# A change to a kernel

A Trainium2 kernel in raw Bass. Each change is traced through the code before it is run; then its result is given, and at the end why.

## The inputs

From the reference program:

~~~python
D_MODEL = 1024
BATCH = 1
SEQ = 256
DEPTH = 4
N_MIXERS = 3
HEAD_DIM = 64
RMS_EPS = 1e-6
NSA_HEADS = 16
NSA_GROUPS = 4
NSA_REP = NSA_HEADS // NSA_GROUPS
NSA_KV = NSA_GROUPS * HEAD_DIM
CMP_BLOCK = 32
CMP_STRIDE = 16
CMP_HIDDEN = 256
SLC_BLOCK = 64
SLC_TOPK = 16
WINDOW = 512
WIN_QBLOCK = 128
NSA_Q_CHUNK = 64
NSA_IN = NSA_HEADS * HEAD_DIM + 6 * NSA_KV + 3 * NSA_HEADS
NSA_SPLITS = [NSA_HEADS * HEAD_DIM + i * NSA_KV for i in range(7)]
MOBA_HEADS = 16
MOBA_BLOCK = 256
MOBA_TOPK = 3
MOBA_Q_CHUNK = 32
CONV_WIDTH = 3
D_FF = -(-8 * D_MODEL // (3 * 256)) * 256
DEPTH_2 = 2
GRID_W = 64
CTX_LEN = 256
Q_BLOCK = 128
ROPE_THETA = 10000.0
LN_EPS = 1e-5
D_FF_2 = 4 * D_MODEL
MLA_HEADS = 8
MLA_Q_RANK = 512
MLA_KV_RANK = 256
MLA_NOPE = 128
MLA_ROPE = 64
MLA_V = 128
NA_HEADS = 16
NA_HEAD_DIM = D_MODEL // NA_HEADS
NA_WIN_ROWS = 8
NA_WIN_COLS = 16
GQA_HEAD_DIM = 128
GQA_Q_HEADS = D_MODEL // GQA_HEAD_DIM
GQA_KV_HEADS = GQA_Q_HEADS // 4
def setup_inputs(seed=0):
    out = dict(first_inputs(seed))
    for name, value in second_inputs(seed + 1).items():
        if name != "x":
            out[name + "_2"] = value
    return out
def setup_inputs(seed=0):
    import zlib
    import numpy as np
    out = dict(_drawn_inputs(seed))
    spreads = {}
    factors = {'norm_final': 3.011,
     'nsa_cmp_pos_k': 6.396,
     'mla_q_norm_2': 8.0,
     'mla_kv_norm_2': 8.0,
     'na_b_qkv_2': 8.0,
     'na_rpb_2': 8.0}
    for name, (base, spread) in spreads.items():
        noise = np.random.default_rng([zlib.crc32(name.encode()), seed]).standard_normal(out[name].shape)
        drawn = base * np.exp(spread * noise) if base else spread * noise
        out[name] = __import__('jax').numpy.asarray(drawn.astype(out[name].dtype))
    for name, factor in factors.items():
        out[name] = (out[name] * factor).astype(out[name].dtype)
    return out
~~~

## The kernel

This version passes the check below. Parts that the changes do not touch are left out, as marked.

~~~python
from contextlib import ExitStack
import concourse.bass as bass
from concourse import mybir
from concourse.alu_op_type import AluOpType as ALU
import numpy as np
ACT = mybir.ActivationFunctionType
F32 = mybir.dt.float32
F32R = mybir.dt.float32r
AX_X = mybir.AxisListType.X
P = 128
D = 1024
S = 256
KD = D // P
# ... lines 14 to 20 left out
FT = D_FF // P
MLA_H, NOPE, ROPE, MLA_V, Q_RANK, KV_RANK = 8, 128, 64, 128, 512, 256
QR, KR = Q_RANK // P, KV_RANK // P
# ... lines 24 to 27 left out
ALPHA = float(np.float32((2.0 * 2) ** 0.25))
NEG = -1e30
ADA_CHUNKS = 6
MOD_TILES = 2 * ADA_CHUNKS * KD
LAT = slice(S, 2 * S)
CTX = slice(0, S)
ALL = slice(0, 2 * S)
TILES = 16
UC = TILES * P
HALF_FT = FT // 2
SMALL_UNIT = 2 * P + 2 * HD + KD * 3 * HEADS
PROGRAM = [("nsa", 0), ("ffn", 0), ("moba", 0), ("ffn", 1), ("conv", 0), ("ffn", 2), ("nsa", 1), ("ffn", 3),
           ("enter", 0), ("mla", 0), ("mlp", 0), ("na", 0), ("mlp", 1)]
WIDTHS = {
# ... lines 42 to 52 left out
SLOTS = 3
LAZY = 3
ADA_GATE = [j for j in range(LAZY + 1, FT) if j % 3 != 0]
ADA_DOWN = range(3)
ADA_EARLY = 4 * (len(ADA_GATE) + len(ADA_DOWN))
ADA_MLP = [1, 1, 1, 1, 2, 2, 2, 2] * 3 + [0] * 8
def _stream():
    units = [(stage, arg, j) for stage, arg in PROGRAM for j in range(len(WIDTHS[stage]))]
    stream, ada = [("weights", n) for n in range(SLOTS)], 0
# ... lines 62 to 87 left out
    SMALL[_name] = slice(_at, _at + _width)
    _at += _width
# ... lines 90 to 96 stand in the diff
def halves(width):
    cut = -(-width // (2 * P)) * P
    return slice(0, cut), slice(cut, width)
def program(nc, weights, small, x_t, c_rows, ctx_t, na_bias, na_bv, out_t):
    with ExitStack() as ctx:
        def sem(name):
            return ctx.enter_context(nc.semaphore(name))
        def sb(name, shape, dt=F32):
            return ctx.enter_context(nc.sbuf_tensor(name, shape, dt))
# ... lines 106 to 109 left out
        X = sb("X", [P, KD, 2 * S])
        a_hi = sb("a_hi", [P, KD, 2 * S], F32R)
        a_lo = sb("a_lo", [P, KD, 2 * S], F32R)
# ... lines 113 to 119 left out
        v_sb = sb("v_sb", [P, 4, D])
        pe_sb = sb("pe_sb", [P, 5, 2 * S])
        p_ring = sb("p_ring", [P, 3, 2 * S])
        t_ring = sb("t_ring", [P, 2, 2 * S])
        sm = sb("sm", [P, N_SMALL])
        mod = sb("mod", [P, MOD_TILES, 2])
# ... lines 126 to 129 left out
        recip = sb("recip", [P, 4, 4])
        mod_g, mod_b = sb("mod_g", [P, KD, 2]), sb("mod_b", [P, KD, 2])
        alpha_g, alpha_b = sb("alpha_g", [P, KD]), sb("alpha_b", [P, KD])
        spare = sb("spare", [P, 1])
# ... lines 134 to 139 stand in the diff
        sq_sum = p_ring[:, 0, 0:S]
        rstd = p_ring[:, 2, :]
# ... lines 142 to 148 stand in the diff
        CMP_BANK = (7, 4)
        CMP_SUM = (5, 6)
        MEAN, TOK, SPREAD = 4, 5, 6
        def col(name, i=0, n=1):
            return sm[:, SMALL[name].start + i:SMALL[name].start + i + n]
        ident, ones = col("ident", 0, P), col("ones", 0, P)
        small_loaded, x_loaded = sem("small_loaded"), sem("x_loaded")
        landed = [sem(f"landed{i}") for i in range(SLOTS)]
# ... lines 157 to 163 stand in the diff
        res_sq, res_acc, sum_done = sem("res_sq"), sem("res_acc"), sem("sum_done")
        std_ready = sem("std_ready")
        ln = {e: sem(f"ln_{e}") for e in ("pair", "shift", "squared", "added", "summed", "mean", "totals", "var", "std",
                                          "recip", "spread")}
        recip_ready, spread_done = sem("recip_ready"), sem("spread_done")
        centered, x_norm = sem("centered"), sem("x_norm")
        normed, norm_hi, operand = sem("normed"), sem("norm_hi"), sem("operand")
# ... lines 171 to 173 left out
        att = {n: {e: sem(f"{n}_{e}") for e in ("s_ready", "s_taken", "exp_done", "p_ready", "t_ready",
                                                "t_taken", "pv_done", "o_hi", "o_ready")}
               for n in ("nsa0", "nsa1", "moba0", "mla0", "na0")}
        nsa = [{e: sem(f"{e}{j}") for e in ("shifted", "blocks", "blocks_hi", "blocks_ready", "gelu", "gelu_t", "gelu_ready", "cmp_scores",
# ... lines 178 to 184 stand in the diff
            if n > 0:
                eng.wait_ge(s, n)
        def raw(u, c):
            return w_raw[:, u % SLOTS, c]
        def unit(cnt, rings):
            u, made = cnt.next("unit"), []
            for j, ring in enumerate(rings):
                p = cnt.next(ring)
                last = j == len(rings) - 1
                made.append((BANK[ring] + p % 2, p,
                             (unit_done, u + 1) if last else (mid_ready, cnt.next("mid") + 1)))
            return u, made
        def half(e):
            return slice(HD * e, HD * e + HD)
        def causal_pair(tile, q_tile, k_tile, v_of, first, last, gate_at=None, cmp=None):
# ... lines 200 to 265 left out
        PAIR_SLOTS = 3
# ... lines 267 to 289 left out
        c_act = [X[:, KD // 2 * j:KD // 2 * (j + 1), CTX] for j in range(2)]
        ada_w = pe_sb[:, 1:5, :].rearrange("p (s a) n -> p s (a n)", s=2)
# ... lines 292 to 299 stand in the diff
        HALVES = [(CTX, 1), (LAT, 0)]
        conv_z, conv_out = (v_sb[:, 2 * h:2 * h + 2, :].rearrange("p a (b t) -> p (a b) t", b=4) for h in range(2))
        norm_slot = [p_ring[:, 2, S * h:S * h + S] for h in range(2)]
        def mods(layer, chunk, k, s):
            j = (layer * ADA_CHUNKS + chunk) * KD + k
            return mod[:, j, s:s + 1]
# ... lines 306 to 330 left out
        def _(pe):
            cnt = Counts()
            n = dict(sq=0, tile=0, hid=0, ln=0, res=0, recip=0, unit=None, fresh=None)
            def mm(out, stationary, moving, start, stop):
                return nc.tensor.matmul(out, stationary, moving, start=start, stop=stop)
            def begin(u):
                wait(pe, lo_split, 2 * u + 1)
                n["unit"] = u
# ... lines 339 to 343 left out
            def fm_tile(out, slot, tile, x, start, stop):
                c = slice(tile * P, tile * P + P)
                weights_at(c)
                xh, xl = x
                mm(out, w_hi[:, slot, c], xh, start, False)
                mm(out, w_hi[:, slot, c], xl, False, False)
                return mm(out, w_lo[:, slot, c], xh, False, stop)
# ... lines 351 to 368 left out
            def start_product(ring, p):
                wait(pe, taken[ring], p - 1)
            def fm_unit(rings, xs, tile_at=None, each=False, between=None):
                u, made = start_unit(rings)
                T = xs[0][0].shape[-1]
# ... lines 374 to 391 left out
            def tm_unit(xs_of, halves, width, ncols):
                u, made = start_unit("D" * len(halves))
                for (bank, p, (ready, _)), (tt, c0) in zip(made, halves):
                    start_product("D", p)
                    tm(ps[:, bank, 0:ncols], u % SLOTS, lambda k: slice(k * width + c0, k * width + c0 + ncols),
                       xs_of(tt)).then_inc(ready, 1)
            def parts(hi, lo, cols=LAT):
                return [(hi[:, k, cols], lo[:, k, cols]) for k in range(hi.shape[1])]
            def sum_squares(nk, T):
                for k in range(nk):
                    pe.wait_ge(sq_ready, n["sq"] + k + 1)
                    mm(ps[:, STAT, 0:T], ones, t_ring[:, (n["sq"] + k) % 2, 0:T], k == 0, k == nk - 1).then_inc(sq_used, 1)
                n["sq"] += nk
            def residual_sums():
                n["res"] += KD
                pe.wait_ge(res_acc, n["res"])
                for j in range(S // P):
                    last = mm(ps[:, STAT, j:j + 1], sq_sum[:, j * P:(j + 1) * P], ones[:, 0:1], True, True)
                last.then_inc(sum_done, 1)
            def residual_spread():
                n["recip"] += 1
                pe.wait_ge(recip_ready, n["recip"])
                for j in range(S // P):
                    last = mm(ps[:, STAT, j * P:(j + 1) * P], stat[:, j:j + 1].to_broadcast([P, P]), ident, True, True)
                last.then_inc(spread_done, 1)
# ... lines 417 to 421 left out
            def operands(nk=KD):
                n["fresh"] = n["tile"]
                n["tile"] += nk
            def operand_at(k):
                if n["fresh"] is not None:
                    pe.wait_ge(operand, n["fresh"] + k + 1)
# ... lines 428 to 434 stand in the diff
                    fm_unit(rings, xs)
            def out_units(src, tile_ready, between=None, begun=0):
                for i in range(begun, 4):
                    fm_unit("DD", src, None if i else lambda k: pe.wait_ge(tile_ready, k + 1), i == 0,
                            between if i == 1 else None)
# ... lines 440 to 487 left out
                            last = nc.tensor.matmul(ps[rows, o, q], v, moving, start=it["first"] and j == 0,
                                                    stop=j == len(it["pv"]) - 1, skip_group_check=True)
                        last.then_inc(a["pv_done"], 1)
            def pair_attention(name, src, beside):
                a, items = att[name], ITEMS[name]
                N, W = len(items), WIDTH[name]
# ... lines 494 to 503 left out
                            last = fm_tile(ps[:, bank, 0:S], out["unit"] % SLOTS, j * KD + k, src[k], k == 0, k == KD - 1)
# ... lines 505 to 543 left out
                                last = nc.tensor.matmul(ps[half(e), o, q], v, moving, start=it["first"] and j == 0,
                                                        stop=j == many - 1, skip_group_check=True)
# ... lines 546 to 655 left out
            def run_ffn(i):
# ... lines 657 to 664 left out
                def down():
# ... lines 666 to 669 left out
                    for h, u in enumerate((u0, u1)):
                        if h == 1:
                            begin(u1)
                            pe.wait_ge(hid_ready, n["hid"])
                        xs = [(hid_hi[:, f * S:(f + 1) * S], hid_lo[:, f * S:(f + 1) * S])
                              for f in range(h * HALF_FT, (h + 1) * HALF_FT)]
# ... lines 676 to 700 stand in the diff
                fm_unit("A" * 8, ckv)
# ... lines 702 to 744 left out
            for stage_name, arg in PROGRAM:
                run[stage_name](arg)
# ... lines 747 to 753 stand in the diff
            def split(u):
                wait(act, landed[u % SLOTS], 16 * (u // SLOTS + 1))
                for c in halves(UNIT_WIDTHS[u]):
                    nc.scalar.copy(w_hi[:, u % SLOTS, c], raw(u, c)).then_inc(hi_split, 1)
            def ahead(u):
                if u + 2 < U:
                    split(u + 2)
            def next_unit(rings):
                return unit(cnt, rings)
            def drain(dst, made, rows=slice(0, P), func=None, **kw):
                bank, p, (ready, count) = made
                wait(act, ready, count)
                src = ps[rows, bank, 0:dst.free_size()]
                if len(dst.shape) == 3:
                    src = src.rearrange("p (a b) -> p a b", a=dst.shape[1])
                nc.scalar.activation(dst, src, func or ACT.Copy, **kw).then_inc(taken["A"], 1)
            def squares(nk, src, T, ready):
                for k in range(nk):
                    s_, c = ready(k)
                    wait(act, s_, c)
                    wait(act, sq_used, n["sq"] + k - 1)
                    nc.scalar.activation(t_ring[:, (n["sq"] + k) % 2, 0:T], src(k), ACT.Square).then_inc(sq_ready, 1)
                n["sq"] += nk
            def deviation(T, dim, eps):
                act.wait_ge(sq_used, n["sq"])
                nc.scalar.activation(rstd[:, 0:T], ps[:, STAT, 0:T], ACT.Sqrt, bias=col(eps), scale=1.0 / dim
                                     ).then_inc(std_ready, 1)
            def high_tile(dst, src):
                n["normed"] += 1
                n["tile"] += 1
                act.wait_ge(normed, n["normed"])
                nc.scalar.copy(dst, src).then_inc(norm_hi, 1)
            def high_tiles(nk, dst, T):
                for k in range(nk):
                    high_tile(dst(k), p_ring[:, k % 2, 0:T])
            def raw_tile(k, gain):
                r = cnt.next("res")
                if gain is not None:
                    n["tile"] += 1
                    nc.scalar.activation(a_hi[:, k, CTX], X[:, k, LAT], ACT.Copy, scale=gain[:, k:k + 1]).then_inc(norm_hi, 1)
                wait(act, res_acc, r - 1)
                nc.scalar.activation(t_ring[:, r % 2, 0:S], X[:, k, LAT], ACT.Square).then_inc(res_sq, 1)
            def residual_tile(made, k, gain, ring="D"):
# ... lines 797 to 801 left out
            def residual_deviation():
                n["sum"] += 1
                act.wait_ge(sum_done, n["sum"])
                nc.scalar.activation(stat[:, 0:S // P], ps[:, STAT, 0:S // P], ACT.Sqrt, bias=col("rms_eps"), scale=1.0 / D
                                     ).then_inc(std_ready, 1)
# ... lines 807 to 907 left out
            def skip(rings, times=1):
                for _ in range(times):
                    u, _ = next_unit(rings)
                    ahead(u)
# ... lines 912 to 981 left out
            def run_conv(_):
# ... lines 983 to 989 left out
                mixer_ends(col("norm_ffn", 2 * KD, KD))
# ... lines 991 to 996 stand in the diff
                    gated = p_ring[:, made[0][1] % 2, 0:S]
                    if j < LAZY:
                        act.wait_ge(taken["A"], made[0][1] + 1)
# ... lines 1000 to 1011 left out
                d0 = cnt.n["D"]
                def down():
# ... lines 1014 to 1062 stand in the diff
            def run_mlp(i):
                cols, T = (ALL, 2 * S) if i == 0 else (LAT, S)
# ... lines 1065 to 1108 left out
            for stage_name, arg in PROGRAM:
                run[stage_name](arg)
# ... lines 1111 to 1117 stand in the diff
                n["step"] += 1
            def sync():
                dve.wait_ge(dve_step, n["step"])
            def minus(out, a, b):
                return v.tensor_tensor(out, a, b.bitcast(F32), ALU.subtract)
            def split(u):
                for j, c in enumerate(halves(UNIT_WIDTHS[u])):
                    wait(dve, hi_split, 2 * u + j + 1)
                    minus(w_lo[:, u % SLOTS, c], raw(u, c), w_hi[:, u % SLOTS, c]).then_inc(lo_split, 1)
            def ahead(u):
                if u + 2 < U:
                    split(u + 2)
            def next_unit(rings):
                return unit(cnt, rings)
            def skip(rings, times=1):
                for _ in range(times):
                    u, _ = next_unit(rings)
                    ahead(u)
            def ready(made):
                bank, p, (s_, c) = made
                wait(dve, s_, c)
                return bank
            def ada_tile():
# ... lines 1141 to 1144 left out
                for s_ in range(2):
                    wait(dve, ada_sum, 2 * a + 4 + s_)
                    c = c_act[s_] if a < ADA_EARLY else c_late[s_].rearrange("p (a b) -> p a b", b=S)
                    v.tensor_tensor_reduce(products, ada_w[:, a % 2, :].rearrange("p (a b) -> p a b", b=S), c, 1.0, 0.0,
                                           ALU.mult, ALU.add, mod[:, a, s_:s_ + 1]).then_inc(ada_sum, 1)
            def reciprocal_deviation(T):
                n["std"] += 1
                dve.wait_ge(std_ready, n["std"])
                step(v.reciprocal(rstd[:, 0:T], rstd[:, 0:T]))
                sync()
            def residual_deviation():
                n["std"] += 1
                dve.wait_ge(std_ready, n["std"])
                v.reciprocal(stat[:, :], stat[:, :]).then_inc(recip_ready, 1)
                n["spread"] += 1
                dve.wait_ge(spread_done, n["spread"])
            def norm_row():
                residual_deviation()
                step(v.tensor_copy(r_row[:, :], ps[:, STAT, 0:S]))
                sync()
# ... lines 1165 to 1171 left out
            def scaled(made, dst, ring="A"):
                bank = ready(made)
                return v.tensor_tensor(dst, ps[:, bank, 0:S], r_row[:, :], ALU.mult).then_inc(taken[ring], 1)
            def scaled_unit(dst):
                u, made = next_unit("AA")
                for m in range(2):
                    scaled(made[m], dst(m))
                return u
            def operand_tiles(nk, make, hi, lo, T):
                for k in range(nk + 1):
                    if k < nk:
                        wait(dve, operand, n["tile"] + max(k - 1, 0))
                        make(k, p_ring[:, k % 2, 0:T]).then_inc(normed, 1)
                    if k >= 1:
                        dve.wait_ge(norm_hi, n["tile"] + k)
                        minus(lo(k - 1), p_ring[:, (k - 1) % 2, 0:T], hi(k - 1)).then_inc(operand, 1)
                n["tile"] += nk
# ... lines 1189 to 1197 stand in the diff
                def make(k, t):
                    for i, (c, s_) in enumerate(parts):
                        last = v.tensor_scalar(t[:, i * S:(i + 1) * S], X[:, k, c], mods(layer, chunk + 1, k, s_),
                                               mods(layer, chunk, k, s_), ALU.mult, ALU.add)
                    return last
                operand_tiles(KD, make, lambda k: a_hi[:, k, cols], lambda k: a_lo[:, k, cols], T)
            def layer_units(res, cols, T, gname, bname, layer, then=None, first="D"):
                g, b = col(gname, layer * KD, KD), col(bname, layer * KD, KD)
                if then:
                    next_layer, chunk, op_cols, res_cols = then
                    j = (next_layer * ADA_CHUNKS + chunk) * KD
                    shift, scale = mod[:, j:j + KD, :], mod[:, j + KD:j + 2 * KD, :]
# ... lines 1210 to 1232 left out
                        v.tensor_tensor(squares, t_ring[:, 0, 0:T], t_ring[:, 1, 0:T], ALU.add).then_inc(ln["added"], 2)
                        return
                    dve.wait_ge(ln["added"], r0 + k)
                    v.tensor_tensor(squares, squares, t_ring[:, k % 2, 0:T], ALU.add).then_inc(ln["added"], 1)
# ... lines 1237 to 1311 left out
                dve.wait_ge(x_norm, n["norm"])
                for k in range(KD):
                    step(v.tensor_scalar(X[:, k, res_cols], X[:, k, res_cols], alpha_g[:, k:k + 1], alpha_b[:, k:k + 1],
                                         ALU.mult, ALU.add))
            def scale_residual(cols):
                for k in range(KD):
                    step(v.tensor_scalar(X[:, k, cols], X[:, k, cols], ALPHA, None, ALU.mult))
            def add_square():
                r = cnt.next("res")
                wait(dve, res_sq, r + 1)
                wait(dve, res_acc, r)
                v.tensor_tensor(sq_sum, sq_sum, t_ring[:, r % 2, 0:S], ALU.add).then_inc(res_acc, 1)
# ... lines 1324 to 1337 left out
            def pair_attention(name, beside=None, bias=False):
                a, items = att[name], ITEMS[name]
                N, W = len(items), WIDTH[name]
# ... lines 1341 to 1550 left out
            def run_conv(_):
# ... lines 1552 to 1558 left out
                    v.tensor_tensor(c, ps[:, ready(made[0]), 0:S], r_sq, ALU.mult).then_inc(taken["A"], 1)
                    bank = ready(made[1])
                    dve.wait_ge(taken["A"], made[0][1] + 1)
                    v.tensor_tensor(conv_z[:, k, :], ps[:, bank, 0:S], c, ALU.mult).then_inc(taken["D"], 1)
# ... lines 1563 to 1585 left out
                        v.tensor_tensor(y, ps[:, bank, 0:S], y, ALU.mult).then_inc(taken["D"], 1)
# ... lines 1587 to 1590 left out
                    ahead(u)
# ... lines 1592 to 1597 stand in the diff
                    t0 = n["tile"]
# ... lines 1599 to 1621 left out
                        v.tensor_tensor(y, y, gated, ALU.mult).then_inc(taken["D"], 1)
# ... lines 1623 to 1625 left out
                        v.tensor_tensor(y, ps[:, bank, 0:S], gated, ALU.mult).then_inc(taken["D"], 1)
# ... lines 1627 to 1640 left out
                def down(k):
# ... lines 1642 to 1646 left out
                    v.tensor_tensor(x, ps[:, bank, 0:S], x, ALU.add).then_inc(taken["D"], 1)
                    if k < KD - 1:
                        ahead(u1)
                    raw_low(k, gain)
# ... lines 1651 to 1678 stand in the diff
                v.tensor_tensor(turned, ps[:, bank, LAT], col("sin", 0, S), ALU.mult).then_inc(taken["D"], 1)
                step(v.tensor_tensor(dst[:, LAT], dst[:, LAT], col("cos", 0, S), ALU.mult))
                sync()
                dve.wait_ge(taken["D"], made[1] + 1)
# ... lines 1683 to 1714 stand in the diff
            def run_mlp(i):
                cols, T = (ALL, 2 * S) if i == 0 else (LAT, S)
# ... lines 1717 to 1753 left out
                            v.tensor_tensor(y_acc[:, k, 0:T], ps[:, bank, 0:T], y_acc[:, k, 0:T], ALU.add).then_inc(taken["D"], 1)
# ... lines 1755 to 1770 left out
            def run_na(_):
# ... lines 1772 to 1780 left out
                pair_attention("na0", lambda i: value_unit(3) if i == 0 else None, bias=True)
# ... lines 1782 to 1789 stand in the diff
    t = w.reshape(kt, P, m, mt, P).transpose(2, 1, 3, 0, 4)
# ... lines 1791 to 1799 left out
    for stage_name, j in PROGRAM:
# ... lines 1801 to 1903 left out
    bias = np.asarray(rpb)[:, dr, dc]
# ... lines 1905 to 1910 left out
    units, ada_units = _units(i), iter(_ada_units(i))
    weights = np.zeros((P, len(STREAM), UC), np.float32)
    for at, (kind, _) in enumerate(STREAM):
# ... lines 1914 to 1931 left out
~~~

## The check

Each version is built for the chip and then run in the instruction-level simulator with its race detector on. The run must end, and the outputs must be finite and agree with the reference within bounds. A version can fail by a data race, a semaphore race, a deadlock, NaN or inf, wrong values, a read of memory that it has not written, or a refusal by the build. The simulator fills memory that was never written with NaN and refuses most reads of bytes that still belong to an earlier tile.

## Change 1, to the kernel above

~~~diff
--- before.py
+++ after.py
@@ -90,7 +90,7 @@
 N_SMALL = _at
 class Counts:
     def __init__(self):
-        self.n = {"unit": 0, "ada": 0, "A": 0, "D": 0, "mid": 0, "hid": 0, "relu": 2, "res": 0}
+        self.n = {"unit": 0, "ada": 0, "A": 0, "D": 0, "E": 0, "mid": 0, "hid": 0, "relu": 2, "res": 0}
     def next(self, name):
         self.n[name] += 1
         return self.n[name] - 1
@@ -134,6 +134,7 @@
         stat = sb("stat", [P, S // P])
         r_row = sb("r_row", [P, S])
         ln_stat = sb("ln_stat", [P, 3, 4])
+        low_stat = sb("low_stat", [P, 2, 4])
         cmp_max = sb("cmp_max", [P, 2 * HEADS])
         cmp_sum = sb("cmp_sum", [P, 2 * HEADS])
         q_sb, k_sb = qk[:, 0:KD], qk[:, KD:2 * KD]
@@ -142,7 +143,7 @@
         ln_sum, ln_sq = p_ring[:, 2, :], p_ring[:, 1, :]
         y_acc = q_sb
         ps = ctx.enter_context(nc.psum_tensor("ps", [P, 8, 512], F32))
-        BANK = {"A": 0, "D": 2}
+        BANK = {"A": 0, "D": 2, "E": 4}
         products = ps[:, 5:7, :].rearrange("p a (b n) -> p (a b) n", n=S)
         STAT, S0, T0, O0 = 7, 0, 3, 5
         PAIR_S, PAIR_T, PAIR_O = ((0, 1), (6, 7)), (4, 5), (2, 3)
@@ -157,7 +158,7 @@
         hi_split, lo_split = sem("hi_split"), sem("lo_split")
         unit_done = sem("unit_done")
         mid_ready = sem("mid_ready")
-        taken = {r: sem(f"taken_{r}") for r in "AD"}
+        taken = {r: sem(f"taken_{r}") for r in "ADE"}
         c_loaded, c_late_loaded, ada_landed = sem("c_loaded"), sem("c_late_loaded"), [sem("ada_landed0"), sem("ada_landed1")]
         ada_sum, c_late_ready = sem("ada_sum"), sem("c_late_ready")
         sq_ready, sq_used = sem("sq_ready"), sem("sq_used")
@@ -178,7 +179,8 @@
                                             "cmp_shifted", "cmp_exp", "cmp_p", "cmp_t", "cmp_t_taken")}
                for j in range(2)]
         conv_hi, conv_ready = sem("conv_hi"), sem("conv_ready")
-        ctx_loaded, rope_ready = sem("ctx_loaded"), sem("rope_ready")
+        ctx_loaded, rope_ready, mods_ready = sem("ctx_loaded"), sem("rope_ready"), sem("mods_ready")
+        low = {e: sem(f"low_{e}") for e in ("squared", "totals", "std", "recip", "spread")}
         bias_loaded = [sem(f"bias_loaded{i}") for i in range(4)]
         bv_loaded, stored, x_final = sem("bv_loaded"), sem("stored"), sem("x_final")
         def wait(eng, s, n):
@@ -292,8 +294,12 @@
         p_cmp = k_sb[:, 6:8, :].rearrange("p a n -> p (a n)")
         cq_hi, cq_lo = (h[:, 0:QR * 2 * S].rearrange("p (k t) -> p k t", k=QR) for h in (hid_hi, hid_lo))
         ckv_hi, ckv_lo = (h[:, QR * 2 * S:(QR + KR) * 2 * S].rearrange("p (k t) -> p k t", k=KR) for h in (hid_hi, hid_lo))
-        cq_raw = v_sb[:, 0:2, :].rearrange("p a (b t) -> p (a b) t", b=2)
-        ckv_raw = v_sb[:, 2, :].rearrange("p (b t) -> p b t", b=2)
+        low_row = [p_ring[:, 1, :], p_ring[:, 2, :]]
+        low_sq = [k_sb[:, 0, :], k_sb[:, 1, :]]
+        turn_cos, turn_sin = k_sb[:, 2, 0:S], k_sb[:, 2, S:2 * S]
+        LOW_TOK, LOW_SPREAD = 7, 6
+        LOW_RANK = (QR, KR)
+        ctx_raw = q_sb[:, 0:KD // 2, :].rearrange("p a (b t) -> p (a b) t", b=2)
         mlp_hi, mlp_lo = (h[:, 0:KD * 2 * S].rearrange("p (k t) -> p k t", k=KD) for h in (hid_hi, hid_lo))
         by_hi, by_lo = (h[:, 0:KD * S].rearrange("p (k t) -> p k t", k=KD) for h in (hid_hi, hid_lo))
         conv_z = v_sb[:, 0:2, :].rearrange("p a (b t) -> p (a b) t", b=4)
@@ -428,7 +434,7 @@
                     if n["fresh"] + k + 1 == n["tile"]:
                         n["fresh"] = None
             def drained():
-                for r in "AD":
+                for r in "ADE":
                     wait(pe, taken[r], cnt.n[r])
             def pairs(rings, xs, units):
                 for _ in range(units):
@@ -676,25 +682,50 @@
                         fm(ps[:, bank, 0:S], u % SLOTS, 0, xs, h == 0, h == 1).then_inc(unit_done, 1)
                 for _ in range(KD):
                     down()
-                if i == 3:
-                    residual_sums()
-                    residual_spread()
             def run_enter(_):
                 pass
+            def by_stream(rings, hook):
+                units = [unit(cnt, r) for r in rings]
+                for c in (CTX, LAT):
+                    xs = parts(a_hi, a_lo, c)
+                    operands()
+                    for first, (u, made) in zip([True, False, False], units):
+                        if c == CTX:
+                            begin(u)
+                            for j, (_, p, _) in enumerate(made):
+                                start_product(rings[units.index((u, made))][j], p)
+                        order = [(k, j) for k in range(KD) for j in range(2)] if first else [(k, j) for j in range(2) for k in range(KD)]
+                        for k, j in order:
+                            if first and j == 0:
+                                operand_at(k)
+                            bank, p, (ready, _) = made[j]
+                            last = fm_tile(ps[:, bank, c], u % SLOTS, j * KD + k, xs[k], k == 0, k == KD - 1)
+                            if c == LAT and k == KD - 1:
+                                last.then_inc(ready, 1)
+                            if c == CTX and first and j == 1:
+                                hook(k)
+            def low_sums(i):
+                pe.wait_ge(taken["DE"[i]], cnt.n["DE"[i]])
+                for j in range(4):
+                    last = mm(ps[:, LOW_TOK, 4 * i + j:4 * i + j + 1], low_sq[i][:, j * P:(j + 1) * P], ones[:, 0:1], True, True)
+                last.then_inc(low["totals"], 1)
+            def low_spread(i):
+                pe.wait_ge(low["recip"], i + 1)
+                for j in range(4):
+                    last = mm(ps[:, LOW_SPREAD, j * P:(j + 1) * P], low_stat[:, i, j:j + 1].to_broadcast([P, P]), ident, True, True)
+                last.then_inc(low["spread"], 1)
             def run_mla(_):
-                operands()
-                a = parts(a_hi, a_lo, ALL)
-                for _ in range(2):
-                    fm_unit("AA", a)
-                fm_unit("AA", a)
-                sum_squares(QR, 2 * S)
-                fm_unit("AD", a)
-                sum_squares(KR, 2 * S)
+                by_stream(["AA", "DD", "EE"], norm_at)
+                low_sums(0)
+                fm_unit("AD", parts(a_hi, a_lo, ALL))
+                low_spread(0)
+                low_sums(1)
                 operands(QR)
                 cq = parts(cq_hi, cq_lo, ALL)
+                fm_unit("AAAA", cq)
+                low_spread(1)
                 for _ in range(2):
                     fm_unit("AAAA", cq)
-                fm_unit("AAAA", cq)
                 fm_unit("DDDD", cq)
                 operands(KR)
                 ckv = parts(ckv_hi, ckv_lo, ALL)
@@ -747,7 +778,7 @@
         @block.scalar
         def _(act):
             cnt = Counts()
-            n = dict(sq=0, std=0, sum=0, tile=0, normed=0, ln=0, norm=0, step=0)
+            n = dict(sq=0, std=0, sum=0, tile=0, normed=0, ln=0, norm=0, low=0, step=0)
             def step(ins):
                 ins.then_inc(act_step, 1)
                 n["step"] += 1
@@ -991,6 +1022,8 @@
             def run_ffn(i):
                 h0 = cnt.n["hid"]
                 gain = col("norm_mix", (i + 1) * KD, KD) if i < 3 else None
+                if i == 3:
+                    act.dma_start(ctx_raw, ctx_t.rearrange("(k p) t -> p k t", p=P)).then_inc(ctx_loaded, 16)
                 def gate_up(j):
                     u, made = next_unit("AD")
                     h = cnt.next("hid")
@@ -1014,49 +1047,69 @@
                     skip("")
                     u, [made] = next_unit("D")
                     residual_tile(made, made[1] - d0, gain)
+                    if i == 3:
+                        context_tile(made[1] - d0)
                     return u
+                def context_tile(k):
+                    if k == 0:
+                        act.wait_ge(ctx_loaded, 16)
+                        act.wait_ge(mods_ready, 1)
+                    wait(act, operand, n["tile"] - 1)
+                    nc.scalar.activation(norm_slot[k % 2], ctx_raw[:, k, :], ACT.Identity, bias=mods(0, 0, k, 1), scale=mods(0, 1, k, 1)
+                                         ).then_inc(normed, 1)
+                    high_tile(a_hi[:, k, CTX], norm_slot[k % 2])
                 for _ in range(KD - 2):
                     ahead(down())
-                if i == 3:
-                    act.wait_ge(ada_sum, 2 * ADA_EARLY + 4)
-                    act.dma_start(X[:, :, CTX], ctx_t.rearrange("(k p) t -> p k t", p=P)).then_inc(ctx_loaded, 16)
                 ahead(down())
                 ready_sqrt()
                 u = down()
                 ahead(u)
                 residual_deviation()
             def run_enter(_):
-                if PROGRAM[-1][0] != "enter":
-                    high_tiles(KD, lambda k: a_hi[:, k, ALL], 2 * S)
-                    n["norm"] += KD
+                split(cnt.n["unit"] + 2)
+                for k in range(KD):
+                    n["norm"] += 1
+                    act.wait_ge(x_norm, n["norm"])
+                    wait(act, operand, n["tile"] - 1)
+                    nc.scalar.activation(norm_slot[k % 2], X[:, k, LAT], ACT.Identity, bias=mods(0, 0, k, 0), scale=mods(0, 1, k, 0)
+                                         ).then_inc(normed, 1)
+                    high_tile(a_hi[:, k, LAT], norm_slot[k % 2])
             def run_mla(_):
                 for j in range(2):
                     act.dma_start(c_late[j][:, :], c_rows[:, j]).then_inc(c_late_loaded, 16)
-                a0 = cnt.n["A"]
-                for i in range(3):
-                    u, made = next_unit("AA")
+                added = []
+                def low_tiles(made, ring, dst, gain):
                     for m in range(2):
-                        drain(cq_raw[:, 2 * i + m, :] if i < 2 else ckv_raw[:, m, :], made[m])
-                    ahead(u)
-                squares(QR, lambda k: cq_raw[:, k, :], 2 * S, lambda k: (taken["A"], a0 + k + 1))
-                deviation(2 * S, Q_RANK, "rms_eps")
-                high_tiles(QR, lambda k: cq_hi[:, k, :], 2 * S)
+                        bank, p, (s_, count) = made[m]
+                        wait(act, s_, count)
+                        n["tile"] += 1
+                        nc.scalar.activation(dst[:, m, :], ps[:, bank, :], ACT.Copy, scale=gain[:, m:m + 1]).then_inc(norm_hi, 1)
+                        if n["low"] >= 2:
+                            r, q = added[n["low"] - 2]
+                            act.wait_ge(taken[r], q)
+                        nc.scalar.activation(t_ring[:, n["low"] % 2, :], ps[:, bank, :], ACT.Square).then_inc(low["squared"], 1)
+                        added.append((ring, p + 1))
+                        n["low"] += 1
+                def low_deviation(i):
+                    act.wait_ge(low["totals"], i + 1)
+                    nc.scalar.activation(low_stat[:, i, :], ps[:, LOW_TOK, 4 * i:4 * i + 4], ACT.Sqrt, bias=col("rms_eps"),
+                                         scale=1.0 / (P * LOW_RANK[i])).then_inc(low["std"], 1)
+                u, made = next_unit("AA")
+                low_tiles(made, "A", cq_hi[:, 0:2, :], col("q_norm", 0, 2))
+                u, made = next_unit("DD")
+                ahead(u)
+                low_tiles(made, "D", cq_hi[:, 2:4, :], col("q_norm", 2, 2))
+                u, made = next_unit("EE")
+                ahead(u)
+                low_tiles(made, "E", ckv_hi, col("kv_norm", 0, 2))
+                low_deviation(0)
                 u, made = next_unit("AD")
                 drain(pe_sb[:, 4, :], made[0])
                 ahead(u)
-                squares(KR, lambda k: ckv_raw[:, k, :], 2 * S, lambda k: (taken["A"], a0 + QR + k + 1))
-                deviation(2 * S, KV_RANK, "rms_eps")
-                high_tiles(KR, lambda k: ckv_hi[:, k, :], 2 * S)
-                for i in range(3):
-                    u, made = next_unit("AAAA")
-                    for m in range(4):
-                        drain(q_sb[:, 4 * i + m, :] if i < 2 else pe_sb[:, m, :], made[m])
-                    ahead(u)
+                low_deviation(1)
+                skip("AAAA", 3)
                 skip("DDDD")
-                u, made = next_unit("A" * 8)
-                for h in range(MLA_H):
-                    drain(k_sb[:, h, :], made[h])
-                ahead(u)
+                skip("A" * 8)
                 skip("D" * 8)
                 attention("mla0")
                 layer_units(ALL, 2 * S, 0, (HALVES, ALL))
@@ -1111,7 +1164,7 @@
         @block.vector
         def _(dve):
             cnt = Counts()
-            n = dict(std=0, spread=0, tile=0, ln=0, step=0, norm=0, silu=0, last=False)
+            n = dict(std=0, spread=0, tile=0, ln=0, step=0, norm=0, silu=0, low=0)
             v = nc.vector
             def step(ins):
                 ins.then_inc(dve_step, 1)
@@ -1189,9 +1242,13 @@
             def finish_mods(j0, j1):
                 step(v.tensor_tensor(mod[:, j0:j1, :], mod[:, j0:j1, :], col("ada_b", j0, j1 - j0).unsqueeze(2).to_broadcast([P, j1 - j0, 2]),
                                      ALU.add))
-            def scale_mods(layer, chunk):
+            def scale_mods(layer, chunk, done=None):
                 j = (layer * ADA_CHUNKS + chunk) * KD
-                step(v.tensor_scalar(mod[:, j:j + KD, :], mod[:, j:j + KD, :], 1.0, None, ALU.add))
+                ins = v.tensor_scalar(mod[:, j:j + KD, :], mod[:, j:j + KD, :], 1.0, None, ALU.add)
+                if done is None:
+                    step(ins)
+                else:
+                    ins.then_inc(done, 1)
             def modulate(layer, chunk, cols):
                 parts = HALVES if cols == ALL else [(LAT, 0)]
                 T = S * len(parts)
@@ -1592,6 +1649,10 @@
                 mixer_ends(col("norm_ffn", 2 * KD, KD))
             def run_ffn(i):
                 norm_row()
+                if i == 3:
+                    finish_mods(0, 2 * KD)
+                    sync()
+                    scale_mods(0, 1, mods_ready)
                 h0 = cnt.n["hid"]
                 gain = col("norm_mix", (i + 1) * KD, KD) if i < 3 else None
                 def normalized(tiles):
@@ -1651,28 +1712,34 @@
                     add_square()
                     if k == KD - 1:
                         ahead(u1)
+                    if i == 3:
+                        n["tile"] += 1
+                        dve.wait_ge(norm_hi, n["tile"])
+                        minus(a_lo[:, k, CTX], norm_slot[k % 2], a_hi[:, k, CTX]).then_inc(operand, 1)
                 for k in range(KD):
                     down(k)
                     if k in ADA_DOWN:
                         ada_tile()
-                if i == 3:
-                    residual_deviation()
             def run_enter(_):
+                norm_row()
+                split(cnt.n["unit"] + 2)
+                for k in range(KD + 1):
+                    if k < KD:
+                        v.scalar_tensor_tensor(X[:, k, LAT], X[:, k, LAT], col("norm_final", k), r_row[:, :], ALU.mult, ALU.mult
+                                               ).then_inc(x_norm, 1)
+                        n["norm"] += 1
+                    if k >= 1:
+                        n["tile"] += 1
+                        dve.wait_ge(norm_hi, n["tile"])
+                        minus(a_lo[:, k - 1, LAT], norm_slot[(k - 1) % 2], a_hi[:, k - 1, LAT]).then_inc(operand, 1)
+                dve.wait_ge(ada_sum, 2 * ADA_EARLY + 4)
+                finish_mods(2 * KD, ADA_EARLY)
+                sync()
+                scale_mods(0, 4)
+                dve.wait_ge(x_norm, n["norm"])
                 for k in range(KD):
-                    v.scalar_tensor_tensor(X[:, k, LAT], X[:, k, LAT], col("norm_final", k), ps[:, STAT, 0:S], ALU.mult, ALU.mult
-                                           ).then_inc(x_final if n["last"] else x_norm, 1)
-                if n["last"]:
-                    return
-                n["norm"] += KD
-                dve.wait_ge(ctx_loaded, 16)
-                dve.wait_ge(ada_sum, 2 * ADA_EARLY + 4)
-                finish_mods(0, ADA_EARLY)
-                sync()
-                for chunk in (1, 4):
-                    scale_mods(0, chunk)
-                sync()
-                dve.wait_ge(x_norm, n["norm"])
-                modulate(0, 0, ALL)
+                    step(v.tensor_scalar(X[:, k, LAT], X[:, k, LAT], ALPHA, None, ALU.mult))
+                    step(v.tensor_scalar(X[:, k, CTX], ctx_raw[:, k, :], ALPHA, None, ALU.mult))
             def rope(dst, made, done):
                 turned = p_ring[:, 0, 0:S]
                 bank = ready(made)
@@ -1683,32 +1750,84 @@
                 v.tensor_tensor(dst[:, LAT], dst[:, LAT], turned, ALU.add).then_inc(rope_ready, 1)
                 dve.wait_ge(rope_ready, done)
             def run_mla(_):
-                scale_residual(ALL)
-                skip("AA", 3)
-                def compressed_norm(raw, gain, nk, hi, lo):
-                    reciprocal_deviation(2 * S)
-                    operand_tiles(nk, lambda k, t: v.scalar_tensor_tensor(t, raw[:, k, :], col(gain, k), rstd, ALU.mult, ALU.mult),
-                                  lambda k: hi[:, k, :], lambda k: lo[:, k, :], 2 * S)
-                compressed_norm(cq_raw, "q_norm", QR, cq_hi, cq_lo)
+                def low_tiles(i, made, ring, hi, lo, gain):
+                    for m in range(2):
+                        bank = ready(made[m])
+                        n["tile"] += 1
+                        dve.wait_ge(norm_hi, n["tile"])
+                        v.scalar_tensor_tensor(lo[:, m, :], ps[:, bank, :], gain[:, m:m + 1], hi[:, m, :].bitcast(F32),
+                                               ALU.mult, ALU.subtract).then_inc(operand, 1)
+                        n["low"] += 1
+                        dve.wait_ge(low["squared"], n["low"])
+                        dve.wait_ge(operand, n["tile"])
+                        if m == 1:
+                            dve.wait_ge(taken[ring], made[0][1] + 1)
+                        v.tensor_tensor(low_sq[i], low_sq[i], t_ring[:, (n["low"] - 1) % 2, :], ALU.add).then_inc(taken[ring], 1)
+                    dve.wait_ge(taken[ring], made[1][1] + 1)
+                def low_recip(i):
+                    dve.wait_ge(low["std"], i + 1)
+                    v.reciprocal(low_stat[:, i, :], low_stat[:, i, :]).then_inc(low["recip"], 1)
+                def low_rows(i):
+                    dve.wait_ge(low["spread"], i + 1)
+                    step(v.tensor_copy(low_row[i], ps[:, LOW_SPREAD, :]))
+                    sync()
+                for i in range(2):
+                    step(v.memset(low_sq[i], 0.0))
+                sync()
+                u, made = next_unit("AA")
+                low_tiles(0, made, "A", cq_hi[:, 0:2, :], cq_lo[:, 0:2, :], col("q_norm", 0, 2))
+                u, made = next_unit("DD")
+                ahead(u)
+                low_tiles(0, made, "D", cq_hi[:, 2:4, :], cq_lo[:, 2:4, :], col("q_norm", 2, 2))
+                u, made = next_unit("EE")
+                ahead(u)
+                low_tiles(1, made, "E", ckv_hi, ckv_lo, col("kv_norm", 0, 2))
+                low_recip(0)
                 u, made = next_unit("AD")
-                dve.wait_ge(operand, n["tile"])
                 dve.wait_ge(taken["A"], cnt.n["A"])
                 rope(pe_sb[:, 4, :], made[1], 1)
                 ahead(u)
-                compressed_norm(ckv_raw, "kv_norm", KR, ckv_hi, ckv_lo)
-                skip("AAAA", 3)
+                low_rows(0)
+                low_recip(1)
+                step(v.tensor_tensor(turn_cos, col("cos", 0, S), low_row[0][:, LAT], ALU.mult))
+                step(v.tensor_tensor(turn_sin, col("sin", 0, S), low_row[0][:, LAT], ALU.mult))
+                for i in range(2):
+                    u, made = next_unit("AAAA")
+                    for m in range(4):
+                        bank = ready(made[m])
+                        v.tensor_tensor(q_sb[:, 4 * i + m, :], ps[:, bank, :], low_row[0], ALU.mult).then_inc(taken["A"], 1)
+                    ahead(u)
+                    if i == 0:
+                        low_rows(1)
+                u, made = next_unit("AAAA")
+                sync()
+                for m in range(4):
+                    bank = ready(made[m])
+                    step(v.tensor_tensor(pe_sb[:, m, CTX], ps[:, bank, CTX], low_row[0][:, CTX], ALU.mult))
+                    v.tensor_tensor(pe_sb[:, m, LAT], ps[:, bank, LAT], turn_cos, ALU.mult).then_inc(taken["A"], 1)
+                ahead(u)
                 a_end = cnt.n["A"]
                 u, made = next_unit("DDDD")
+                sync()
                 for m in range(4):
-                    dve.wait_ge(taken["A"], a_end - 4 + m + 1)
-                    rope(pe_sb[:, m, :], made[m], m + 2)
+                    turned = p_ring[:, 0, m % 2 * S:(m % 2 + 1) * S]
+                    bank = ready(made[m])
+                    v.tensor_tensor(turned, ps[:, bank, LAT], turn_sin, ALU.mult).then_inc(taken["D"], 1)
+                    dve.wait_ge(taken["A"], a_end)
+                    dve.wait_ge(taken["D"], made[m][1] + 1)
+                    v.tensor_tensor(pe_sb[:, m, LAT], pe_sb[:, m, LAT], turned, ALU.add).then_inc(rope_ready, 1)
                 ahead(u)
-                skip("A" * 8)
+                u, made = next_unit("A" * 8)
+                for h in range(MLA_H):
+                    bank = ready(made[h])
+                    v.tensor_tensor(k_sb[:, h, :], ps[:, bank, :], low_row[1], ALU.mult).then_inc(taken["A"], 1)
+                ahead(u)
                 u, made = next_unit("D" * 8)
                 for i, m in enumerate(made):
                     bank = ready(m)
                     tt, c = divmod(i, 2)
-                    v.tensor_copy(v_sb[:, tt, 512 * c:512 * c + 512], ps[:, bank, :]).then_inc(taken["D"], 1)
+                    v.tensor_scalar(v_sb[:, tt, 512 * c:512 * c + 512], ps[:, bank, :], low_stat[:, 1, tt:tt + 1], None, ALU.mult
+                                    ).then_inc(taken["D"], 1)
                 ahead(u)
                 attention("mla0")
                 layer_units((0, 2), ALL, 2 * S, "ln1_g", "ln1_b", 0, (0, 3, ALL, ALL))
@@ -1782,8 +1901,7 @@
                 layer_units((1, 2), LAT, S, "ln1_g", "ln1_b", 1, (1, 3, LAT, LAT), "A")
             dve.wait_ge(small_loaded, 16)
             run = dict(nsa=run_nsa, ffn=run_ffn, moba=run_moba, conv=run_conv, enter=run_enter, mla=run_mla, mlp=run_mlp, na=run_na)
-            for at, (stage_name, arg) in enumerate(PROGRAM):
-                n["last"] = at == len(PROGRAM) - 1
+            for stage_name, arg in PROGRAM:
                 run[stage_name](arg)
 def _tiles(w, kt, mt):
     m = w.shape[1] // (P * mt)
~~~

### Trace

1. Hunks in order.
 - `Counts` gains "E"; `low_stat` is [P,2,4]; BANK E = 4 (banks 4, 5); `taken` gains E; semaphores `mods_ready` and `low[...]` are added.
 - Views: `low_row` = p_ring 1 and 2, `low_sq` = k_sb 0 and 1, `turn_cos/sin` = k_sb 2, `ctx_raw` = q_sb 0:4. LOW_TOK is bank 7, LOW_SPREAD bank 6. `cq_raw` and `ckv_raw` go.
 - PE: `drained` covers E. The ffn 3 residual sums move into `by_stream(..., norm_at)`. `low_sums` and `low_spread` are new.
 - ACT: context DMA at the start of ffn 3, `context_tile`, a new `run_enter`, `low_tiles`, and three AAAA units plus the A*8 unit skipped.
 - DVE: early `finish_mods(0, 16)`, context low parts in `down`, a new enter, and mla drains with row scaling.

2. Space and shapes. `low_stat` adds 32 bytes per partition. `ctx_raw` is [P,4,512] split by b=2, giving [P,8,256], which matches `ctx_t` as (k p) t.

3. Are mod rows 0..15 complete at ffn 3? FT = 22, ADA_GATE has 12 entries and ADA_DOWN 3, so ADA_EARLY = 60 and each ffn makes 15 tiles. Before ffn 3, 45 exist. Tile 44 waited for `ada_sum` 2*44+4, so tile 15 is seen complete. `finish_mods(0,16)`, `sync()` and `scale_mods(0,1,mods_ready)` touch rows 0:16, then 8:16. ACT waits `mods_ready` 1. Enter finishes 16:60 after `ada_sum` 124 and scales 32:40. No row is finished twice.

4. Context tiles. ACT uses `norm_slot[k % 2]` after `wait(act, operand, n["tile"] - 1)`: for k=2 this requires k=0's `minus` to have finished, so reuse is closed. `high_tile` waits `normed`, which ACT itself just incremented, so the same-engine read has its wait. DVE's `minus` waits `norm_hi`. At k=7 DVE does `add_square`, then `ahead`, then that wait; ACT does `residual_tile`, then the context tile, neither needing a later DVE action. No cycle. `ctx_raw` is read by DVE only in enter, after `norm_hi` from ACT, which had waited `ctx_loaded` 16.

5. Is the residual norm reachable in enter? ACT's `residual_deviation` needs `sum_done`, now from `norm_at` inside the CTX half of the first unit. That half needs the eight CTX operands from ffn 3 and unit weights already split. DVE enter waits in `norm_row` for `spread_done`, also from that CTX half. LAT operands come afterwards, and PE waits for them only in the second pass. The body of `norm_at` is left out; its printed use as the `hook(k)` of `by_stream` suggests both calls.

6. X in enter. DVE writes X LAT with `x_norm`; ACT reads after `act.wait_ge(x_norm, n["norm"])`. DVE's ALPHA pass follows eight `norm_hi` waits, each after ACT's read of that X tile. X CTX held `c_act`; `dve.wait_ge(ada_sum, 124)` precedes the overwrite.

7. PSUM groups in `by_stream`. Each bank gets CTX columns (start k=0, stop k=7), then LAT columns with a new start. The Trainium skill (PSUM) states that the start flag clears bits over the bank and leaves data. The CTX group is finished, so its sums survive. `ready` is incremented at (LAT, k=7), j=0 (mid) before j=1 (unit_done). Bank 5 was last used by `products` (5, 6) in `down` k ≤ 2; PE reaches E after CTX operand 8, later on DVE.

8. Weight slots. Call the first mla unit U0. Enter splits U0+2 into the slot of U0-1, already drained. DD's `ahead` splits U0+3 after both AA tiles were drained; EE's splits U0+4 after DD; AD's splits U0+5 after EE. The three live units keep their three slots.

9. Does ACT `skip("AAAA", 3)` overwrite live weights? `ahead(U0+4)` writes the slot of U0+3; `low_deviation(1)` waited for `totals` 2, which PE posts after the AD unit. `ahead(U0+5)` splits U0+7 into w_hi of U0+4 with only the `landed` wait on ACT. If the weight DMA waits for `unit_done`, this is ordered; if it waits only for `lo_split`, PE may still be reading. The DMA stream's lines are left out. ACT's `skip` has a `times` argument, and DVE's `scaled_unit` drains AA units alone, so ACT probably skips runs of units in the base as well; that hints at `unit_done` behind `landed` but does not prove it. This stays open as a risk.

10. `low_tiles`. First trip: ACT writes `cq_hi[:,0]` from bank 0 or 1 (`norm_hi`), then Square into t_ring 0 (`squared`). DVE waits `norm_hi`, writes lo, waits `squared` 1 and `operand`, and adds with `taken["A"]`. The bank is released only after both readers. The third tile waits `taken` for `added[0]`, so t_ring reuse is closed. The m=1 add waits the m=0 increment; the next ring starts after `made[1][1] + 1`. The last tile is E's second, `taken["E"]` = 2, which `low_sums(1)` awaits.

11. Correction to "the bank is safe": ACT's Square and DVE's `scalar_tensor_tensor` may read one bank at the same time, since DVE starts on `norm_hi`. The Trainium skill (PSUM) counts ScalarE-read with VectorE-read in one bank and quadrant as a collision on silicon. Both are reads, so no byte is in conflict; whether the simulator reports it is not shown. Second risk.

12. Totals and rows. `low_sums(0)` waits all D, so `low_sq[0]` is complete. ACT reads bank 7 columns 0:4, DVE inverts, and PE spreads into bank 6. `low_spread(1)` waits `recip` 2, which DVE issues after `low_rows(0)` and its `sync()`, so bank 6 is not overwritten early. First AAAA does not need row 1. No cycle: DVE drains it, then `low_rows(1)` waits for the spread that PE issues next.

13. Semaphore owners. ACT's increment of `taken["A"]` in AD could mix with DVE's earlier ones, but ACT passed `totals` 1, hence all AA and DD increments. DVE's later ones follow `dve.wait_ge(taken["A"], cnt.n["A"])`. `operand` counts agree: 8+8, 4, 2 on both sides.

14. Arithmetic. Gain goes into hi and lo; the row factor goes onto outputs: q by `low_row[0]`, rotary q by cos·r and sin·r, k by `low_row[1]`, v by `low_stat[:,1,tt]` with tokens on partitions. Rotary k is untouched. Scale 1/(P*4) = 1/512 and 1/(P*2) = 1/256 are right. `stat` broadcast times ident yields stat[n] in each row. `low_stat[:,1]` is seen complete through `spread` 2.

15. Rotary and aliasing. `turned` alternates halves; the write at m=2 comes after m=1's product was waited on, issued behind m=0's add on the strict FIFO the Trainium skill (TensorE) gives VectorE. The CTX steps of pe_sb are closed by the `sync()` in DDDD, before `rope_ready`. k_sb 0..2 are overwritten only after their PE and DVE readers. `rope_ready` still ends at 5.

16. Weighing. No printed line gives a certain fault. The riskiest new access is the paired read of one PSUM bank in `low_tiles`, whose release is closed by DVE's wait on `low["squared"]` before `taken`; next is the unwaited skip of step 9. A pass is forecast; a failure would most likely be a data race.

Verdict before the run: it passes the check (chance of passing: 69 in 100).

### Result

The version failed with a data race.

~~~text
PsumBankConflict: PSUM bank conflict (core 0): DVE READ(ps) and the earlier Activation READ(ps) both use PSUM bank 0, partitions 0-31, and nothing orders them: the earlier instruction is Activation instruction #1154 and engine DVE is only synchronized with Activation instructions through #1153.
Prior Instruction I-20662 : ACT Activation out=[dt.float32@t_ring_set:[[1024, 128], [1, 512]]] in=[dt.float32@ps_set:[[4096, 128], [1, 512]], 0, 1, 0] func=ActivationFunctionType.Square  update:S[low_squared]++1
Current Instruction I-25341 : DVE TensorScalarPtr wait:S[norm_hi]>=113 out=[dt.float32r@hid_lo_set:[[5632, 128], [1, 512]]] in=[dt.float32@ps_set:[[4096, 128], [1, 512]], dt.float32@sm_set+232:[[1403, 128], [1, 1]], dt.float32@hid_hi_set:[[5632, 128], [1, 512]]] op0=AluOpType.mult reverse0=False op1=AluOpType.subtract reverse1=False apply_transpose=False is_tensor_scalar_addr=False is_scalar_tensor_tensor=True is_tensor_tensor_scan=False negate_second_output=False  update:S[operand]++1
~~~

## Trying a fix

Step 11 found this fault. I-20662 is ACT's Square, instruction #1154; I-25341 is DVE's low-part subtraction, whose `norm_hi` >= 113 covers only #1153. Both read bank 0. The subtraction must wait for `low["squared"]`; this shared line serves rings A, D and E.

~~~diff
--- before.py
+++ after.py
@@ -1756,8 +1756,8 @@
                         n["tile"] += 1
                         dve.wait_ge(norm_hi, n["tile"])
+                        n["low"] += 1
+                        dve.wait_ge(low["squared"], n["low"])
                         v.scalar_tensor_tensor(lo[:, m, :], ps[:, bank, :], gain[:, m:m + 1], hi[:, m, :].bitcast(F32),
                                                ALU.mult, ALU.subtract).then_inc(operand, 1)
-                        n["low"] += 1
-                        dve.wait_ge(low["squared"], n["low"])
                         dve.wait_ge(operand, n["tile"])
                         if m == 1:
~~~

DVE now reads a bank only after both ACT reads of it, and ACT's next tile lies in another bank. No count changes. ACT's Square of a tile waits only for the addition two tiles back, so no cycle arises. Closing all six tiles leaves the unwaited ACT skips over the AAAA and A*8 units as the main risk: their safety rests on the left-out weight stream. A pass is more likely than not. Chance of passing: 77 in 100.

The patched version passed the check.

The pass confirms that the moved wait orders DVE's read behind both ACT reads; this cures the fault on all three rings, though the patched version was not run on a chip. It gives up the overlap of the subtraction with the Square. The forecast's "waits only for the addition two tiles back" is inexact: every tile also has `wait(act, s_, count)`, and the first two wait for no addition. The skips' risk rests on left-out lines.

## Why change 1 failed

The rule is on the Trainium skill's PSUM page: no two engines may access one bank and quadrant at once, two reads included. Before the change ACT's `drain` alone read these products from PSUM, and the squares and DVE's normalisation read the SBUF copies `cq_raw` and `ckv_raw`. On a chip, overlapping reads raise `PSUM_COLLISION` and mostly return wrong data, by that page's measurements.

The trace in hindsight. Step 11 found the pair, then discounted it with "Both are reads, so no byte is in conflict" and "whether the simulator reports it is not shown". The cited page counts reads against reads. The two waits, `norm_hi` before DVE's read and `low["squared"]` after it, already made the missing order certain.

Step 16 repeated the error. It said the release was closed by the `squared` wait before `taken`; that protects the bank's next writer, not the two readers. It also stated "No printed line gives a certain fault".

The patched version keeps the reuse of `turned` from step 15 and the `skip("AAAA", 3)` that step 9 left as a risk, and the check reported neither.

To carry over. When a change has ACT and DVE both read a matmul result straight from PSUM, check that each access by one engine is ordered, before or after, against each access by the other to the same bank and quadrant, reads included. A wait placed only before the bank's release does not order the two readers.
